# A change to a kernel

A Trainium2 kernel in raw Bass. Each change is traced through the code before it is run; then its result is given, and at the end why.

## The inputs

From the reference program:

~~~python
D_MODEL = 2048
BATCH = 1
SEQ = 512
DEPTH = 1
DEC_BATCH = 8
DEC_SEQ = 1
PAST_LEN = 2048
PAGE_SIZE = 128
D_POOL = D_MODEL // 2
POOL_WINDOWS = (2, 4, 8, 16)
N_POOL_GROUPS = len(POOL_WINDOWS)
POOL_GROUP = D_POOL // N_POOL_GROUPS
POOL_MAX = max(POOL_WINDOWS)
D_ATTN = D_MODEL - D_POOL
HEAD_DIM = 64
N_HEADS = D_ATTN // HEAD_DIM
DILATED_PATTERNS = ((128, 1), (512, 4), (2048, 16))
WIN_MAX = max(w for w, _ in DILATED_PATTERNS)
BAND_BLOCK = 128
D_IN = 2 * D_POOL + 4 * D_ATTN
RMS_EPS = 1e-6
kernel_name = 'hybrid_pool_dilated_swa_step'
_drawn_inputs = setup_inputs
def setup_inputs(seed: int = 0) -> dict:
    key = jax.random.key(seed)
    ks = jax.random.split(key, 12)
    l_win = min(WIN_MAX, PAST_LEN)
    f32 = jnp.float32
    return {
        'x_prompt': jax.random.normal(ks[0], (BATCH, SEQ, D_MODEL), f32),
        'x_sample': jax.random.normal(ks[1], (DEC_BATCH, DEC_SEQ, D_MODEL), f32),
        'state_pool': jax.random.normal(ks[2], (DEPTH, DEC_BATCH, POOL_MAX - 1, D_POOL), f32),
        'cache_k_win': jax.random.normal(ks[3], (DEPTH, DEC_BATCH, l_win, N_HEADS, HEAD_DIM), f32),
        'cache_v_win': jax.random.normal(ks[4], (DEPTH, DEC_BATCH, l_win, N_HEADS, HEAD_DIM), f32),
        'norm_g': 1.0 + 0.05 * jax.random.normal(ks[5], (DEPTH, D_MODEL), f32),
        'w_in': jax.random.normal(ks[6], (DEPTH, D_MODEL, D_IN), f32) * D_MODEL ** -0.5,
        'pool_w': jax.random.normal(ks[7], (DEPTH, N_POOL_GROUPS, POOL_GROUP, POOL_GROUP), f32) * POOL_GROUP ** -0.5,
        'pool_scale': 1.0 + 0.1 * jax.random.normal(ks[8], (DEPTH, D_POOL), f32),
        'w_out': jax.random.normal(ks[9], (DEPTH, D_POOL + D_ATTN, D_MODEL), f32) * (D_POOL + D_ATTN) ** -0.5,
        'final_norm_g': 1.0 + 0.05 * jax.random.normal(ks[10], (D_MODEL,), f32),
    }
def setup_inputs(seed=0):
    import zlib
    import numpy as np
    out = dict(_drawn_inputs(seed))
    spreads = {}
    factors = {}
    for name, (base, spread) in spreads.items():
        noise = np.random.default_rng([zlib.crc32(name.encode()), seed]).standard_normal(out[name].shape)
        drawn = base * np.exp(spread * noise) if base else spread * noise
        out[name] = __import__('jax').numpy.asarray(drawn.astype(out[name].dtype))
    for name, factor in factors.items():
        out[name] = (out[name] * factor).astype(out[name].dtype)
    return out
~~~

## The kernel

This version passes the check below. Parts that the changes do not touch are left out, as marked.

~~~python
from contextlib import ExitStack
import concourse.bass as bass
import numpy as np
from concourse import mybir
from concourse.alu_op_type import AluOpType as ALU
F32 = mybir.dt.float32
F32R = mybir.dt.float32r
ACT = mybir.ActivationFunctionType
AX_X = mybir.AxisListType.X
P = 128
D_MODEL = 2048
SEQ = 512
NB = 8
NT = SEQ + NB
# ... lines 15 to 22 left out
KT = D_MODEL // P
CHUNKS = ((0, 6), (6, 11), (11, 16))
CK = 6
SLOTS = 3
NCH = 18
COL_OF = (2048, 3072, 4096, 0, 1024, 5120)
QT = SEQ // P
SQ = 32
SQS = P // SQ
# ... lines 32 to 44 left out
OUT_K = (0, 1, 2, 3, 4, 5, 8, 9, 10, 11, 12, 6, 7, 13, 14, 15)
SPLIT_ORDER = (0, 1, 2, 11, 12, 15)
RELOADED = (0, 1, 2)
STAGED = (8, 9, 10, 3, 11, 12, 4, 5, 13, 14)
# ... lines 49 to 93 left out
C_ID, C_DIST, C_NLOG, C_SLOPE, C_SB, C_INV, C_IW, C_OWN, C_END = np.cumsum(
# ... lines 95 to 122 left out
def layer_step(nc, x_prompt, x_sample, state_pool, cache_k, cache_v, norm_g, w_in, pool_w,
               pool_scale, w_out, final_g, consts, y_prompt, y_sample, pool_state_p, k_win_p,
               v_win_p, pool_state_s, k_new, v_new):
    with ExitStack() as ctx:
# ... lines 127 to 130 left out
        def sem(name):
            return ctx.enter_context(nc.semaphore(name))
        xp = x_prompt.rearrange("b (t p) d -> (b p) t d", p=P)
        xs = x_sample.rearrange("b s d -> (b s) d")
        wi = w_in.rearrange("l (k p) e -> (l p) k e", p=P)
# ... lines 136 to 159 left out
        mov_hi = sb("mov_hi", [P, KT, NT], F32R)
        mov_lo = sb("mov_lo", [P, KT, NT], F32R)
# ... lines 162 to 166 left out
            def take(n):
                at[0] += n
                assert at[0] <= PARTS_R, at[0]
                return parts[:, at[0] - n:at[0]]
            return take
        take = part_carver()
        q_hl, k_hh, k_ll = take(SEQ), take(SEQ), take(SEQ)
        pt_hi, pt_lo = (take(QT * SEQ).rearrange("p (j x) -> p j x", j=QT) for _ in range(2))
        v_hl = take(QT * 4 * E).rearrange("p (j x) -> p j x", j=QT)
        pooled_hi, pooled_lo = (take(2 * NT).rearrange("p (c x) -> p c x", c=2) for _ in range(2))
        stg_hi, stg_lo = take(NT), take(NT)
        pw_hi, pw_lo = (take(512).rearrange("p (c d) -> p c d", c=2) for _ in range(2))
        take = part_carver()
        form_hi, form_lo = ({f: take(WING).rearrange("p (k x) -> p k x", k=KQ)
                             for f in FORMS} for _ in range(2))
        far_hi, far_lo = ([take(FORM) for _ in range(2)] for _ in range(2))
        w_raw = sb("w_raw", [P, SLOTS, CK, P])
        tab = sb("tab", [P, C_END])
        rstd_bc = sb("rstd_bc", [P, NT])
# ... lines 186 to 190 left out
        ident = tab[:, C_ID:C_ID + P]
        def carver():
            at = [0]
            def take(n):
                at[0] += n
                assert at[0] <= ARENA, at[0]
                return arena[:, at[0] - n:at[0]]
            return take
# ... lines 199 to 205 stand in the diff
        xg_smp = take(NB * KT)
        ss_x = take((QT + 1) * QT).rearrange("p (t c) -> p t c", t=QT + 1)
        take = carver()
        kk = take(POS * P)
        z_q = take(NT)
        st_nat = take(P)
        z_k, z_v = take(NT), take(NT)
        v_nat = z_v[:, 0:SEQ]
        pbuf = [take(SEQ), take(SEQ)]
        z_gp = [take(NT), take(NT)]
        z_ga = take(NT)
        lev = [take(LW) for _ in range(3)]
        nbias = take(SEQ)
        o_side = take(SEQ)
        attn = take(NT)
        th = take(NT)
        vv = take(POS * P)
        q_rep = take(P)
        row_sq = [take(SQ) for _ in range(3)]
# ... lines 225 to 229 left out
        part_st, part_t = take(2 * SQ), take(2 * SQ)
        away, share, share_sq = take(SQ), take(SQ), take(SQ)
        own_share = take(2 * NB)
        t16 = take(16)
        u_sq, k_sq = take(2 * SQ), take(SEQ)
        mix_in = [kk[:, NT * i:NT * i + NT] for i in range(5)] + [z_q]
        take = carver()
# ... lines 237 to 240 left out
        take = carver()
# ... lines 242 to 260 left out
        snap = {"w11": rstd_bc[:, 0:HT], "s1": rstd_bc[:, HT:NT], "s2": extra[:, FORM:FORM + HT],
# ... lines 262 to 266 left out
        b1 = arena[:, at:at + 4 * NT].rearrange("p (k x) -> p k x", k=KQ)
        at = 3208 + 7784
        b2 = arena[:, at:at + 4 * NT].rearrange("p (k x) -> p k x", k=KQ)
        nt1_raw, t3_raw = (arena[:, 3336 + WING * i:3336 + WING * i + WING].rearrange(
            "p (k x) -> p k x", k=KQ) for i in range(2))
        nt2_raw, t4_raw = b1[:, :, HT:NT], b2[:, :, 0:HT]
# ... lines 273 to 277 left out
        def pooled_at(pr):
            return lev[2 - pr // 2 % 2][:, 16:16 + NT]
# ... lines 280 to 283 left out
        least, den_s = part_st[:, 0:2], part_st[:, SQ:SQ + 2]
        least_all, total, r_total = (small[:, 2 * i:2 * i + 2] for i in range(3))
        pj = [[bank(f"pj{a}{b}") for b in range(2)] for a in range(2)]
        ps_s = bank("ps_s")
        ps_t = bank("ps_t")
# ... lines 289 to 299 stand in the diff
        first_hi, first_lo = sem("first_hi"), sem("first_lo")
        g_turned, g_ready, xg_done = sem("g_turned"), sem("g_ready"), sem("xg_done")
        sq_a, sq_p, sq_pm = sem("sq_a"), sem("sq_p"), sem("sq_pm")
        ss_done = sem("ss_done")
        g_in, tab_in, ps_in = sem("g_in"), sem("tab_in"), sem("ps_in")
        x_turned = sem("x_turned")
        x_hi_done = sem("x_hi_done")
        x_lo_done = sem("x_lo_done")
# ... lines 308 to 310 left out
        raw_in = [sem(f"raw_in{i}") for i in range(SLOTS)]
# ... lines 312 to 352 left out
        av_done = sem("av_done")
        av_sum = sem("av_sum")
# ... lines 355 to 361 stand in the diff
        m_hi_done, m_split = sem("m_hi_done"), sem("m_split")
        yt_done = sem("yt_done")
# ... lines 364 to 372 left out
        a_in, b_in, c_in, e_in = x_then_quarter[0:4]
        r_in = x_then_quarter[4:6]
# ... lines 375 to 377 left out
        link_out, met, c21_out = sem("link_out"), sem("met"), sem("c21_out")
# ... lines 379 to 420 left out
        def w_at(n):
# ... lines 422 to 425 left out
            return tuple(w[:, :, at:at + P] for w in w_both(c))
        def w_both(c):
# ... lines 428 to 433 left out
            return tuple(a[:, 0:HP * (hi - lo)].rearrange("p (k x) -> p k x", k=hi - lo)
                         for a in flat)
        def out_bank(d):
            return (ps_s, ps_o) if d == 2 else pj[1 if d in (1, KT - 1) else 0]
# ... lines 438 to 454 left out
            return {"a": a, "b": b, "c": pj[1][1], "d": pj[0][1]}
        def av_bank(pr):
# ... lines 457 to 462 stand in the diff
        block = ctx.enter_context(nc.Block())
        @block.sync
        def _(sp):
            def load_chunk(n):
                t, c = chunk_of(n)
                lo, hi = span_of(n)
                dst = w_raw[:, n % SLOTS, 0:hi - lo, :]
                if n >= SLOTS:
                    sp.wait_ge(w_lo_done, n - 2)
                if TAIL <= n < TAIL + SLOTS:
                    last = ("std2x", "std2y", "s4")[n - TAIL]
                    sp.wait_ge(unit_lo, RING_N[DUOS - 1, last] + 1)
                if n < IN_CHUNKS:
                    at = COL_OF[t] + P * (n // NCH)
                    sp.dma_start(dst, wi[:, lo:hi, at:at + P]).then_inc(raw_in[n % SLOTS], 16)
                    return
                cols = slice(P * t, P * t + P)
                if n >= TAIL and c > 0:
                    for at, k, m in (((0, 8, 5), (5, 6, 1)), ((0, 7, 1), (1, 13, 3)))[c - 1]:
                        sp.dma_start(dst[:, at:at + m, :],
                                     wo[:, k:k + m, cols]).then_inc(raw_in[n % SLOTS], 16)
                elif c == 2:
                    sp.dma_start(dst[:, 0:2, :], wo[:, 6:8, cols]).then_inc(raw_in[n % SLOTS], 16)
                    sp.dma_start(dst[:, 2:5, :], wo[:, 13:16, cols]).then_inc(raw_in[n % SLOTS], 16)
# ... lines 487 to 500 stand in the diff
                sp.dma_start(to, rows[t][:, :, P * pr:P * pr + P]).then_inc(done, 16)
            def spread_rows(pr, i):
# ... lines 503 to 509 left out
                for a in range(SQS):
                    sp.dma_start(to[:, SQ * a:SQ * a + SQ],
                                 row_sq[i][SQ * a:SQ * a + NB, :].unsqueeze(1).to_broadcast(
                                     [NB, PARTS, SQ])).then_inc(row_in[i], 16)
# ... lines 514 to 521 left out
            def reload(i):
                k = OUT_K[i]
# ... lines 524 to 528 left out
            def load_split(i):
                k = OUT_K[i]
                c = 0 if i < 6 else (1 if i < 11 else 2)
                sp.wait_ge(stg_st, 32 * len(STAGED))
                sp.wait_ge(w_used, IN_CHUNKS - 1 + c)
                sp.dma_start(mov_hi[:, i, :].bitcast(F32), hi_dram[k]).then_inc(mov_in[i], 16)
                sp.dma_start(mov_lo[:, i, :].bitcast(F32), lo_dram[k]).then_inc(mov_in[i], 16)
# ... lines 536 to 541 left out
            def load_res(d):
# ... lines 543 to 546 left out
                sp.dma_start(x_res[q][0:NB, SEQ:SEQ + P], xs[:, cols]).then_inc(xr_in[q], 16)
# ... lines 548 to 582 left out
            for step in range(STEPS):
# ... lines 584 to 601 left out
                for pr, j, p in due(step):
# ... lines 603 to 619 left out
                    if j == p.kn + 3:
                        sp.wait_ge(k_turned, pr + 1)
                        for a in range(SQS):
                            at = P * pr + SQ * a
                            sp.dma_start(k_sq_out[:, :, at:at + SQ],
                                         k_sq[SQ * a:SQ * a + SQ, :].rearrange(
                                             "p (c x) -> p c x", x=SQ)).then_inc(kv_st, 16)
# ... lines 627 to 683 left out
            for s, n in ((kv_st, KV_ST // 16 * PAIRS), (kn_st, PAIRS), (vn_st, PAIRS),
                         (us_st, SQS * PAIRS), (up_st, SQS * PAIRS), (hist_st, 1),
                         (pmix_st, len(RELOADED)), (stg_st, 2 * len(STAGED)),
                         *((y_st[q], OUT_ST[q] // 16 + SQS * ((KT - q) // 3)) for q in range(3)),
# ... lines 688 to 690 left out
        def _(pe):
            def keep_busy(n):
                for _ in range(n):
# ... lines 694 to 709 stand in the diff
                    pe.wait_ge(x_lo_done, k - 2)
                for t in range(QT):
                    tr = pe.transpose(x_banks[k % 4][:, P * t:P * t + P],
                                      x_nat[:, t, P * k:P * k + P], ident)
                tr.then_inc(x_turned, 1)
            def chunk(n):
# ... lines 716 to 735 left out
                for k in order:
                    if n == 0 and k in (0, 2):
                        pe.wait_ge(first_lo if k == 0 else w_lo_done, 1)
                    if n < 3:
# ... lines 740 to 746 stand in the diff
                    for i, (w, m) in enumerate(((whi, mov_hi), (whi, mov_lo), (wlo, mov_hi))):
                        for h in range(2):
                            own = slice(HT * h, HT * h + HT)
                            if n >= IN_CHUNKS:
                                own = (slice(0, HP), slice(HP, NT))[h]
# ... lines 752 to 762 stand in the diff
                            turn(ps_s[:, P * i:P * i + P], rstd[:, i:i + 1].to_broadcast([P, P]))
                        turn(ps_m[:, 0:NB], rstd[0:NB, QT:QT + 1].to_broadcast([NB, P]),
                             NB).then_inc(rs_turned, 1)
                mm.then_inc(w_used, 1)
            def half_chunk(d, c):
# ... lines 768 to 772 left out
                for k in range(lo, hi):
                    whi, wlo = (w[:, k - lo, :] for w in w_at(n))
                    for i, (w, m) in enumerate(((whi, mov_hi), (whi, mov_lo), (wlo, mov_hi))):
                        mm = pe.matmul(out_bank(d)[0][:, 0:HN], w, m[:, k, HP:NT],
# ... lines 777 to 779 left out
            def row_chunk(b, c):
                lo, hi = TAIL_CHUNKS[c]
                for k in range(lo, hi):
                    whi, wlo = (w[:, k - lo, :] for w in w_both(c))
                    for i, (m, w) in enumerate(((mov_hi, whi), (mov_lo, whi), (mov_hi, wlo))):
# ... lines 785 to 789 left out
            def turn(dst, src, n=P):
                return pe.transpose(dst, src, ident[0:n, 0:n])
# ... lines 792 to 806 left out
            def turn_p(pr, h, u):
# ... lines 808 to 813 left out
                for i, at in UNITS[u]:
                    for b in range(i + 1):
                        tr = turn(ps_t[:, at + P * b:at + P * b + P],
                                  pbuf[r % 2][:, at + P * b:at + P * b + P])
                tr.then_inc(p_turned, 1)
# ... lines 819 to 850 left out
            def attention(pr, j, p):
# ... lines 852 to 862 left out
                if j == 10:
# ... lines 864 to 870 left out
                    turn(ps_o[:, 0:n], st_nat[0:n, :], n).then_inc(st_t, 1)
                    for t in range(QT):
                        tr = turn(ps_m[:, P * t:P * t + P], z_v[:, P * t:P * t + P])
                    tr.then_inc(v_nat_t, 1)
# ... lines 875 to 911 left out
            def duo_step(p, k):
# ... lines 913 to 936 left out
                if k == 5:
                    pe.wait_ge(link_out, 4 * p + 4)
                    unit(p, "w22", "a", [form_x("t4")])
                    if p > 0:
                        pe.wait_ge(met, 4 * p)
# ... lines 942 to 950 stand in the diff
                    duo_step(*duo_at(step))
                if chunk_at(step) is not None and chunk_at(step) < TAIL:
# ... lines 953 to 955 left out
            def turn_half(d):
                q = d % 2
                rows_to, smp_to = ((ps_t, ps_m), (ps_s, ps_o))[q]
# ... lines 959 to 975 left out
        def _(act):
            def split_hi(n):
                t, c = chunk_of(n)
                lo, hi = span_of(n)
                act.wait_ge(raw_in[n % SLOTS], raw_count(n))
# ... lines 981 to 984 left out
                act.activation(w_at(n)[0][:, 0:hi - lo, :], w_raw[:, n % SLOTS, 0:hi - lo, :],
                               ACT.Copy).then_inc(w_hi_done, 1)
            def square_x(t):
                act.wait_ge(sq_p, 1)
                if t == 2:
# ... lines 990 to 1008 stand in the diff
                    split_hi(k // 5)
            def qk_hi(pr, h):
# ... lines 1011 to 1014 left out
                act.activation(q_hl[own, :], z_q[own, 0:SEQ], ACT.Copy).then_inc(qk_hi_done, 1)
                act.activation(k_hh[own, :], z_k[own, 0:SEQ], ACT.Copy).then_inc(qk_hi_done, 1)
                act.activation(k_hh[other, :], z_k[own, 0:SEQ], ACT.Copy).then_inc(qk_hi_done, 1)
# ... lines 1018 to 1024 left out
            def norm_unit(pr, h, u):
                for i, at in UNITS[u]:
# ... lines 1027 to 1029 left out
                    a = act.activation(pb_, pb_, ACT.Copy, scale=rden[:, i:i + 1])
                a.then_inc(normed, 1)
            def p_hi(pr, h, u):
# ... lines 1033 to 1035 left out
                for i, at in UNITS[u]:
                    a = act.activation(pt_hi[:, 0:i + 1, P * i:P * i + P],
                                       ps_t[:, at:at + P * (i + 1)].rearrange(
                                           "p (j x) -> p j x", j=i + 1), ACT.Copy)
# ... lines 1040 to 1057 left out
            def side(pr, h):
# ... lines 1059 to 1062 left out
                act.activation(o_side[own, :], ps_o[other, :], ACT.Copy).then_inc(side_done, 1)
            def early(pr, j, p):
# ... lines 1065 to 1080 left out
                if j == 11:
                    act.wait_ge(v_nat_t, pr + 1)
                    act.activation(v_nat, ps_m[:, :], ACT.Copy).then_inc(v_nat_c, 1)
# ... lines 1084 to 1087 left out
                    act.activation(
                        lev[0][:, 16 + SEQ:LW].rearrange("p (b s) -> p b s", b=NB)[:, :, 0:HIST],
                        ps_o[:, 0:NB * HIST].rearrange("p (b s) -> p b s", b=NB),
                        ACT.Copy).then_inc(st_c, 1)
                if j == 17:
# ... lines 1093 to 1095 left out
                    act.activation(pooled_hi[:, pr % 2, :], pooled_at(pr),
                                   ACT.Copy).then_inc(pooled_hi_done, 1)
            def stage_hi(k, src):
# ... lines 1099 to 1101 left out
                act.activation(stg_hi[:, :], src, ACT.Copy).then_inc(stg_hi_done, 1)
            def late(pr, j, p):
# ... lines 1104 to 1139 left out
                if j == 2 and pr % 2 == 1:
                    act.wait_ge(pw_in, 16 * (pr // 2) + 16)
                    act.activation(pw_hi[:, :, :], pw_raw, ACT.Copy).then_inc(pw_hi_done, 1)
# ... lines 1143 to 1161 left out
            def branch_hi(i):
# ... lines 1163 to 1171 left out
                act.activation(mov_hi[:, i, :], branch_tile(i), ACT.Copy).then_inc(m_hi_done, 1)
            def half_evict(d):
# ... lines 1174 to 1176 left out
                act.activation(y_sq[d % 3][:, 0:HN], out_bank(d)[0][:, 0:HN],
                               ACT.Copy).then_inc(half_out, 1)
# ... lines 1179 to 1188 left out
            def form_hi_of(f):
# ... lines 1190 to 1192 left out
                act.wait_ge(stg_st, 32 * len(STAGED))
                act.activation(form_hi[f], form_raw[f], ACT.Copy).then_inc(m_hi_done, 1)
            def unit_hi_of(p, u):
# ... lines 1196 to 1205 left out
                elif n == 0:
                    act.wait_ge(pv_done, 2 * PAIRS)
                    act.wait_ge(pool_mixed, PAIRS)
                    act.wait_ge(stg_st, 32 * len(STAGED))
# ... lines 1210 to 1213 left out
            def snapshot(p, u):
# ... lines 1215 to 1221 left out
                act.activation(snap[u], bank[:, 0:HT], ACT.Copy).then_inc(link_out, 1)
            def take_c21(p):
                act.wait_ge(unit_used, RING_N[p, "std2y"] + 1)
                act.wait_ge(yt_done, FIRST + 2 * p + 1)
                act.activation(both[:, 0:HT], duo_banks(p)["a"][:, 0:HT],
                               ACT.Copy).then_inc(c21_out, 1)
# ... lines 1228 to 1239 left out
            for step in range(STEPS):
                if step == 5:
                    act.wait_ge(rs_turned, 1)
                    act.activation(rstd_bc[:, 0:SEQ], ps_s[:, :], ACT.Copy)
                    act.activation(rstd_bc[:, SEQ:NT], ps_m[:, 0:NB], ACT.Copy).then_inc(rstd_in, 1)
# ... lines 1245 to 1251 left out
                if IN_CHUNKS + SEVEN - 2 <= step < IN_CHUNKS + AFTER:
                    for p, u in units_ahead(step):
                        unit_hi_of(p, u)
# ... lines 1255 to 1261 stand in the diff
                if step == 2:
                    square_x(1)
                if step == 3:
# ... lines 1265 to 1301 left out
            for lo, hi in zip(Y_AT, Y_AT[1:-1] + (LAST,)):
                act.activation(y[:, 3, lo:hi], y[:, 3, lo:hi], ACT.Copy,
                               scale=rstd[:, 3:4]).then_inc(f_out_a, 1)
            for b in range(2):
# ... lines 1306 to 1312 left out
                for lo, hi in zip(ROW_AT[2:], ROW_AT[3:]):
                    act.activation(y[:, b, lo:hi], y[:, b, lo:hi], ACT.Copy,
                                   scale=rstd[:, b:b + 1]).then_inc(f_out_a, 1)
                if b == 0:
                    act.activation(y_s[0:NB, 0:LAST], y_s[0:NB, 0:LAST], ACT.Copy,
                                   scale=rstd[0:NB, QT:QT + 1]).then_inc(f_out_a, 1)
            lo, hi = ROW_AT[2:4]
            act.wait_ge(f_out_a, 7)
# ... lines 1321 to 1326 stand in the diff
                pool.tensor_tensor(junk_p[:, cols], x_nat[:, 3, cols], x_nat[:, 3, cols],
                                   ALU.mult).then_inc(sq_pm, 1)
            pool.dma_start(tab[:, P:C_END], consts[:, P:C_END]).then_inc(tab_in, 16)
# ... lines 1330 to 1334 left out
            def send_k_row(pr):
                pool.wait_ge(row_in[1], 16 * SQS * (pr + 1))
                pool.dma_start(kn_out[:, P * pr:P * pr + P], kk[0:P:PARTS, new_pos]).then_inc(kn_st, 16)
            def send_v_row(pr):
                pool.wait_ge(row_in[2], 16 * SQS * (pr + 1))
                pool.dma_start(vn_out[:, P * pr:P * pr + P], vv[0:P:PARTS, new_pos]).then_inc(vn_st, 16)
            def send_split(k):
                pool.wait_ge(stg_split, STAGED.index(k) + 1)
                pool.dma_start(hi_dram[k], stg_hi[:, :].bitcast(F32)).then_inc(stg_st, 16)
                pool.dma_start(lo_dram[k], stg_lo[:, :].bitcast(F32)).then_inc(stg_st, 16)
            def send_u(pr):
                pool.wait_ge(u_turned, pr + 1)
                for a in range(SQS):
                    cols = slice(P * pr + SQ * a, P * pr + SQ * a + SQ)
                    lo, hi = SQ * a, SQ * a + SQ
                    pool.dma_start(pss_out[:, HIST - 1, cols],
                                   u_sq[lo:lo + NB, SQ:2 * SQ]).then_inc(us_st, 16)
                    pool.dma_start(psp_out[:, cols], u_sq[hi - HIST:hi, 0:SQ]).then_inc(up_st, 16)
            def send_turned(pr, h, u):
                pool.wait_ge(p_turned, 6 * pr + 3 * h + u + 1)
                rows = p_dram[6 * pr + 3 * h + u, 0:UNIT_N[u]].rearrange("(b c) q -> c b q", c=SQ)
                for a in range(SQS):
                    own = slice(SQ * a, SQ * a + SQ)
                    pool.dma_start(rows[:, :, own], turn_slot(u)[own, :].rearrange(
                        "p (b r) -> p b r", r=SQ)).then_inc(y_st[TURN_SLOT[u]], 16)
# ... lines 1360 to 1380 left out
            def send_tile(d):
                pool.wait_ge(yt_done, d + 1)
                rows = y_dram[d].rearrange("(c r) x -> r c x", r=SQ)
                for a in range(SQS):
                    own = slice(SQ * a, SQ * a + SQ)
                    pool.dma_start(rows[:, :, own], y_sq[d % 3][own, :].rearrange(
                        "p (c x) -> p c x", x=SQ)).then_inc(y_st[d % 3], 16)
# ... lines 1388 to 1390 left out
        def _(dve):
# ... lines 1392 to 1402 left out
            def split_lo(n):
# ... lines 1404 to 1407 left out
                dve.tensor_tensor(to_lo[:, 0:hi - lo, :], w_raw[:, n % SLOTS, 0:hi - lo, :],
                                  to_hi[:, 0:hi - lo, :].bitcast(F32),
                                  ALU.subtract).then_inc(w_lo_done, 1)
            dve.memset(mov_lo[:, KT - 1, 0:HT].bitcast(F32), 0.0).then_inc(blank, 1)
            dve.memset(stat[:, :], 0.0)
            dve.sem_inc(tile_out, 2)
# ... lines 1414 to 1433 stand in the diff
                    dve.tensor_tensor(w_lo[:, 0, own, :], w_raw[:, 0, own, :],
                                      w_hi[:, 0, own, :].bitcast(F32),
                                      ALU.subtract).then_inc(first_lo if k == 0 else w_lo_done, 1)
                if k in (5, 10):
                    split_lo(k // 5)
            def take_tile(n, a, dsts, scale=1.0):
                dve.wait_ge(w_used, n + 2)
                for i, (dst, h, c0, c1) in enumerate(dsts):
# ... lines 1442 to 1445 left out
            def whole(z):
                return [(z[:, 0:HT], 0, 0, HT), (z[:, HT:NT], 1, 0, HT)]
            def qk_lo(pr, h):
# ... lines 1449 to 1451 left out
                dve.tensor_tensor(q_hl[other, :], z_q[own, 0:SEQ], q_hl[own, :].bitcast(F32),
                                  ALU.subtract)
                for i, dst in enumerate((own, other)):
                    dve.wait_ge(qk_hi_done, n + 2 + i)
                    o = dve.tensor_tensor(k_ll[dst, :], z_k[own, 0:SEQ], k_hh[own, :].bitcast(F32),
                                          ALU.subtract)
# ... lines 1458 to 1505 left out
            def head_out(pr, h):
                own, other = own_other(h)
                if h == 0 and pr > 0:
                    dve.wait_ge(stg_split, STAGED.index(PAIRS + pr - 1) + 1)
# ... lines 1510 to 1512 left out
            def keys(pr, t):
                lo, hi = POS_AT[t]
                dve.wait_ge(k_in, 48 * pr + 48)
                dve.wait_ge(row_in[0], 16 * SQS * (pr + 1))
                if t == 2:
                    dve.wait_ge(row_in[1], 16 * SQS * (pr + 1))
# ... lines 1519 to 1535 left out
            def values(pr, t):
# ... lines 1537 to 1539 left out
                if t == 2:
                    dve.wait_ge(row_in[2], 16 * SQS * (pr + 1))
# ... lines 1542 to 1570 left out
            def turn_rows(pr, i):
                z = (z_q, z_k, z_v)[i]
                dve.wait_ge(tile_out, 6 * pr + 3 + i)
                if pr > 0:
                    dve.wait_ge(row_in[i], 16 * SQS * pr)
                dve.transpose(row_sq[i].rearrange("p (a b) -> p a b", b=NB),
                              z[:, SEQ:NT].unsqueeze(1).to_broadcast(
                                  [P, SQ // NB, NB])).then_inc(row_turned[i], 1)
            def part_least(pr):
# ... lines 1580 to 1586 left out
                dve.tensor_tensor(by_seq(away), mins, spread(least_all),
                                  ALU.subtract).then_inc(away_done, 1)
# ... lines 1589 to 1642 left out
            def split_pooled(pr):
                dve.wait_ge(pooled_hi_done, pr + 1)
                dve.tensor_tensor(pooled_lo[:, pr % 2, :], pooled_at(pr),
                                  pooled_hi[:, pr % 2, :].bitcast(F32),
                                  ALU.subtract).then_inc(pooled_split, 1)
            def branch_lo(i):
                dve.wait_ge(m_hi_done, after_split(i))
                dve.tensor_tensor(mov_lo[:, i, :], branch_tile(i), mov_hi[:, i, :].bitcast(F32),
                                  ALU.subtract).then_inc(m_split, 1)
            def early(pr, j, p):
# ... lines 1653 to 1675 left out
                if j == 15:
                    if pr >= 2 and pr - 2 in STAGED:
                        dve.wait_ge(stg_split, STAGED.index(pr - 2) + 1)
# ... lines 1679 to 1709 left out
            def stage_lo(k, src):
                dve.wait_ge(stg_hi_done, STAGED.index(k) + 1)
                dve.tensor_tensor(stg_lo[:, :], src, stg_hi[:, :].bitcast(F32),
                                  ALU.subtract).then_inc(stg_split, 1)
            def late(pr, j, p):
# ... lines 1715 to 1757 left out
                if j == 2 and pr % 2 == 1:
                    dve.wait_ge(pw_hi_done, pr // 2 + 1)
                    dve.tensor_tensor(pw_lo[:, :, :], pw_raw, pw_hi[:, :, :].bitcast(F32),
                                      ALU.subtract).then_inc(pw_split, 1)
# ... lines 1762 to 1770 left out
                if j == p.ur:
                    dve.wait_ge(tile_out, 6 * pr + 6)
                    if pr > 0:
                        dve.wait_ge(us_st, 16 * SQS * pr)
                        dve.wait_ge(up_st, 16 * SQS * pr)
                    dve.transpose(u_sq[:, 0:SQ], lev[0][:, 16 + SEQ - SQ:16 + SEQ])
                    dve.transpose(u_sq[:, SQ:2 * SQ].rearrange("p (a b) -> p a b", b=NB),
                                  lev[0][:, 31 + SEQ:LW:16].unsqueeze(1).to_broadcast(
                                      [P, SQ // NB, NB])).then_inc(u_turned, 1)
# ... lines 1780 to 1783 left out
                if j == 16:
# ... lines 1785 to 1794 left out
                    dve.scalar_tensor_tensor(out=pooled[:, SEQ:NT], in0=total[:, samp],
                                             scalar=iw, in1=lev[0][:, samp], op0=ALU.mult,
                                             op1=ALU.subtract).then_inc(mean_done, 1)
                    dve.wait_ge(mean_done, 3 * pr + 2)
                    dve.tensor_tensor(pooled[:, 0:16], t16, lev[0][:, 16:32],
                                      ALU.subtract).then_inc(mean_done, 1)
# ... lines 1801 to 1818 left out
            def turn_out(d):
# ... lines 1820 to 1828 left out
                dve.transpose(to[:, SEQ:SEQ + SQ].rearrange("p (a b) -> p a b", b=NB),
                              hi[:, HP:HN].unsqueeze(1).to_broadcast(
                                  [P, SQ // NB, NB])).then_inc(yt_done, 1)
            def add_res(d):
                q = d % 3
                if d == 0:
                    for s, n in ((kn_st, 1), (vn_st, 1), (us_st, SQS), (up_st, SQS)):
# ... lines 1836 to 1839 left out
                op = ALU.subtract if d >= FIRST and (d - FIRST) % 2 == 1 else ALU.add
# ... lines 1841 to 1852 left out
            def whole_x(i):
                own = slice(KQ * i, KQ * i + KQ)
# ... lines 1855 to 1866 stand in the diff
            def form_sums(i):
                lo, hi = slice(0, HT), slice(HT, NT)
                if i == 0:
# ... lines 1870 to 1872 left out
                    dve.tensor_tensor(nt1_raw, b1[:, :, lo], b1[:, :, hi],
                                      ALU.subtract).then_inc(form_sum, 1)
                    dve.tensor_tensor(t3_raw, b2[:, :, hi], b1[:, :, hi],
                                      ALU.subtract).then_inc(form_sum, 1)
                    return
                dve.wait_ge(form_sum, 4)
                dve.scalar_tensor_tensor(out=nt2_raw, in0=t3_raw, scalar=-1.0, in1=b1[:, :, lo],
                                         op0=ALU.mult, op1=ALU.subtract).then_inc(form_sum, 1)
                dve.wait_ge(form_sum, 5)
                dve.scalar_tensor_tensor(out=t4_raw, in0=nt2_raw, scalar=-1.0, in1=b2[:, :, lo],
                                         op0=ALU.mult, op1=ALU.subtract).then_inc(form_sum, 1)
            def form_lo_of(f):
                dve.wait_ge(m_hi_done, len(SPLIT_ORDER) + FORMS.index(f) + 1)
                dve.tensor_tensor(form_lo[f], form_raw[f], form_hi[f].bitcast(F32),
                                  ALU.subtract).then_inc(m_split, 1)
            def unit_lo_of(p, u):
# ... lines 1889 to 1891 left out
                if u[0:4] == "std2":
                    dve.scalar_tensor_tensor(out=lo, in0=raw_of[u], scalar=-1.0,
                                             in1=hi.bitcast(F32), op0=ALU.mult,
                                             op1=ALU.subtract).then_inc(unit_lo, 1)
                else:
                    dve.tensor_tensor(lo, raw_of[u], hi.bitcast(F32),
                                      ALU.subtract).then_inc(unit_lo, 1)
# ... lines 1899 to 1922 left out
            def turn_both(d):
# ... lines 1924 to 1926 left out
                dve.transpose(to[:, SEQ:SEQ + SQ].rearrange("p (a b) -> p a b", b=NB),
                              both[:, SEQ:NT].unsqueeze(1).to_broadcast(
                                  [P, SQ // NB, NB])).then_inc(yt_done, 1)
# ... lines 1930 to 1934 left out
            def duo_out(p, k):
                if k == 1 and p > 0:
                    dve.wait_ge(c21_out, p)
                    meet(p - 1, both[:, HT:NT], duo_banks(p - 1)["d"], "s3", "std2y")
# ... lines 1939 to 1942 left out
                if k == 5 and p < DUOS:
# ... lines 1944 to 1946 left out
                    meet(p, both[:, HT:NT], banks["c"], "s2", "s4")
                    dve.wait_ge(met, 4 * p + 3)
                    turn_both(FIRST + 2 * p)
            for step in range(STEPS):
# ... lines 1951 to 1964 left out
                for d in range(KT - 2):
                    if step == done_at(d) + 1 and d < FIRST:
                        turn_out(d)
                    if step == added_at(d):
                        add_res(d)
                if step == 2:
                    dve.wait_ge(sq_pm, XP)
                    dve.tensor_reduce(ss_x[:, 3, 0:1], junk_p, AX_X, ALU.add).then_inc(ss_done, 1)
                if step == 3:
                    dve.wait_ge(sq_a, 3)
                    dve.wait_ge(ss_done, 1)
                    dve.tensor_reduce(ss, ss_x, AX_X, ALU.add).then_inc(ss_done, 1)
# ... lines 1977 to 2107 left out
~~~

## The check

Each version is built for the chip and then run in the instruction-level simulator with its race detector on. The run must end, and the outputs must be finite and agree with the reference within bounds. A version can fail by a data race, a semaphore race, a deadlock, NaN or inf, wrong values, a read of memory that it has not written, or a refusal by the build. The simulator fills memory that was never written with NaN and refuses most reads of bytes that still belong to an earlier tile.

## Change 1, to the kernel above

~~~diff
--- before.py
+++ after.py
@@ -199,7 +199,7 @@
         take = carver()
         x_nat = take(QT * D_MODEL).rearrange("p (t d) -> p t d", t=QT)
         x_smp = take(D_MODEL)
-        junk_a = [take(SEQ) for _ in range(2)]
+        smp_blk, smp_t = take(SEQ), take(SEQ)
         junk_l = [take(D_MODEL), x_smp]
         junk_p = take(D_MODEL)
         g_rows, g_t = take(P), take(KT)
@@ -289,11 +289,14 @@
         ps_o = bank("ps_o")
         ps_m = bank("ps_m")
         x_banks = (pj[1][0], pj[1][1], ps_s, ps_t)
-        x_cols = tuple(P * k for k in (0, 2, 4, 6, 10, 13, 16))
-        x_part = (0,) * 2 + (1,) * 2 + (2,) * 2 + (3,) * 4 + (4,) * 3 + (5,) * 3
+        x_at = (0, 1, 2, 4, 6, 8, 10, 13, 16)
+        x_cols = tuple(P * k for k in x_at)
         XP = len(x_cols) - 1
-        x_then_quarter = [sem(f"x_then_quarter{i}") for i in range(XP)]
-        x_in = x_then_quarter
+        x_part = tuple(c for c in range(XP) for _ in range(x_at[c], x_at[c + 1]))
+        x_then_quarter = [sem(f"x_then_quarter{i}") for i in range(6)]
+        mov_in = {i: sem(f"mov_in{i}") for i, k in enumerate(OUT_K) if k in STAGED}
+        x_in = x_then_quarter + [mov_in[3], mov_in[4]]
+        first_in = mov_in[5]
         X_IN = 16
         xs_in, id_in = sem("xs_in"), sem("id_in")
         blank = sem("blank")
@@ -355,7 +358,6 @@
         attn_gated, mixed = sem("attn_gated"), sem("mixed")
         pmix_st = sem("pmix_st")
         stg_hi_done, stg_split, stg_st = sem("stg_hi_done"), sem("stg_split"), sem("stg_st")
-        mov_in = {i: sem(f"mov_in{i}") for i, k in enumerate(OUT_K) if k in STAGED}
         kn_st, vn_st, us_st, up_st = sem("kn_st"), sem("vn_st"), sem("us_st"), sem("up_st")
         kv_st, hist_st = sem("kv_st"), sem("hist_st")
         mix_back = [sem(f"mix_back{i}") for i in range(len(RELOADED))]
@@ -457,6 +459,8 @@
             return ps_o if pr < PAIRS - 1 else ps_m
         def pv_at(p, h):
             return p.s[h] + (6 if p is FINAL else 9)
+        def mov_count(i):
+            return 32 + 16 * (i in (3, 4, 5))
         def own_other(h):
             return slice(E * h, E * h + E), slice(E * (1 - h), E * (1 - h) + E)
         samp = slice(31 + SEQ, LW, 16)
@@ -487,14 +491,23 @@
                 else:
                     at = OUT_K[lo]
                     sp.dma_start(dst, wo[:, at:at + hi - lo, cols]).then_inc(raw_in[n % SLOTS], 16)
-            sp.dma_start(ident, consts[:, C_ID:C_ID + P]).then_inc(id_in, 16)
-            sp.dma_start(g_rows[0:KT, :], norm_g[0].rearrange("(k p) -> k p", p=P)).then_inc(g_in, 16)
-            sp.dma_start(x_smp[0:NB, :], xs).then_inc(xs_in, 16)
-            for c in range(XP):
+            def load_x(c):
                 cols = slice(x_cols[c], x_cols[c + 1])
                 sp.dma_start(x_nat[:, :, cols], xp[:, :, cols]).then_inc(x_in[c], 16)
-                if c % 2 == 0:
-                    load_chunk(c // 2)
+            load_x(0)
+            sp.dma_start(ident, consts[:, C_ID:C_ID + P]).then_inc(id_in, 16)
+            sp.dma_start(w_raw[:, 0, 0:2, :], wi[:, 0:2, COL_OF[0]:COL_OF[0] + P]).then_inc(first_in, 16)
+            load_x(1)
+            sp.dma_start(w_raw[:, 0, 2:CK, :],
+                         wi[:, 2:CK, COL_OF[0]:COL_OF[0] + P]).then_inc(raw_in[0], 16)
+            for c in (2, 3, 4):
+                load_x(c)
+            load_chunk(1)
+            for c in (5, 6):
+                load_x(c)
+            load_chunk(2)
+            load_x(7)
+            sp.dma_start(x_smp[0:NB, :], xs).then_inc(xs_in, 16)
             def load_past(dst, rows, pr, t, done):
                 lo = POS_AT[t][0]
                 to = dst[:, P * lo:P * (lo + POS_T[t])].rearrange("p (s x) -> p s x", x=P)
@@ -694,16 +707,11 @@
                     pe.matmul(ps_s[:, 0:HT], mov_lo[:, KT - 1, 0:P], mov_lo[:, KT - 1, 0:HT],
                               start=True, stop=True)
             pe.wait_ge(blank, 1)
-            keep_busy(11)
+            keep_busy(7)
             pe.wait_ge(id_in, 16)
             pe.wait_ge(g_in, 16)
             pe.transpose(ps_m[:, 0:KT], g_rows[0:KT, :], ident[0:KT, 0:KT]).then_inc(g_turned, 1)
             keep_busy(2)
-            pe.wait_ge(xs_in, 16)
-            for k in range(KT):
-                tr = pe.transpose(ps_o[:, NB * k:NB * k + NB], x_smp[0:NB, P * k:P * k + P],
-                                  ident[0:NB, 0:NB])
-            tr.then_inc(g_turned, 1)
             def turn_x(k):
                 pe.wait_ge(x_in[x_part[k]], 16)
                 if k >= 4:
@@ -740,7 +748,7 @@
                         pe.wait_ge(x_lo_done, k + 2)
                     if n >= IN_CHUNKS and t < 3:
                         if k in mov_in:
-                            pe.wait_ge(mov_in[k], 32)
+                            pe.wait_ge(mov_in[k], mov_count(k))
                         else:
                             pe.wait_ge(m_split, after_split(k))
                     whi, wlo = (w[:, k - lo, :] for w in w_at(n))
@@ -752,11 +760,11 @@
                             mm = pe.matmul(dst[h][:, 0:own.stop - own.start], w, m[:, k, own],
                                            start=(k == 0 and i == 0),
                                            stop=(c == 2 and k == KT - 1 and i == 2))
-                    if n == 0 and k == 1:
-                        for i in range(2, 6):
-                            turn_x(i)
-                    if n < 3 and 2 <= k < KT - 4:
-                        turn_x(k + 4)
+                    if n == 0 and k in (1, 2):
+                        turn_x(2 * k)
+                        turn_x(2 * k + 1)
+                    if n < 3 and 3 <= k < KT - 3:
+                        turn_x(k + 3)
                     if n == 5 and k == 13:
                         pe.wait_ge(rs_done, 4)
                         for i in range(QT):
@@ -942,9 +950,10 @@
                     rest(p, "std2x", "ad", first="d")
             for step in range(STEPS):
                 if step == 0:
-                    for k in range(2):
-                        turn_x(k)
-                    keep_busy(8)
+                    turn_x(0)
+                    keep_busy(3)
+                    turn_x(1)
+                    keep_busy(2)
                     pe.sem_inc(w_used, 1)
                 if duo_at(step) in [(p, k) for p in range(DUOS) for k in range(DUO_STEPS)] + [
                         (DUOS, 0)]:
@@ -990,19 +999,26 @@
                     act.wait_ge(sq_a, 1)
                 act.activation(junk_l[t % 2], x_nat[:, t, :], ACT.Square,
                                accum_out=ss_x[:, t, 0:1]).then_inc(sq_a, 1)
+            act.dma_start(g_rows[0:KT, :], norm_g[0].rearrange("(k p) -> k p", p=P)).then_inc(g_in, 16)
+            act.wait_ge(xs_in, 1)
+            smp = xs.rearrange("b (k q c) -> q b k c", q=SQS, c=SQ)
+            for a in range(SQS):
+                act.dma_start(smp_blk[SQ * a:SQ * a + NB, :].rearrange("b (k c) -> b k c", c=SQ),
+                              smp[a]).then_inc(xs_in, 16)
             act.wait_ge(cleared, 1)
             act.activation(stat[:, 36:37], stat[:, 35:36], ACT.Sqrt)
             act.wait_ge(g_ready, 1)
-            act.wait_ge(xg_done, 1)
-            act.activation(mov_hi[:, :, SEQ:NT], xg_smp.rearrange("p (k b) -> p k b", k=KT),
-                           ACT.Copy).then_inc(x_hi_done, 1)
             for k in range(KT):
                 act.wait_ge(x_turned, k + 1)
                 act.activation(mov_hi[:, k, 0:SEQ], x_banks[k % 4][:, :], ACT.Copy,
                                scale=g_t[:, k:k + 1]).then_inc(x_hi_done, 1)
+                if k == 0:
+                    act.wait_ge(xg_done, 1)
+                    act.activation(mov_hi[:, :, SEQ:NT], xg_smp.rearrange("p (k b) -> p k b", k=KT),
+                                   ACT.Copy).then_inc(x_hi_done, 1)
                 if k < 2:
                     own = slice(0, 2) if k == 0 else slice(2, CK)
-                    act.wait_ge(raw_in[0], 16)
+                    act.wait_ge(first_in if k == 0 else raw_in[0], 16)
                     act.activation(w_hi[:, 0, own, :], w_raw[:, 0, own, :],
                                    ACT.Copy).then_inc(first_hi if k == 0 else w_hi_done, 1)
                 if k in (5, 10):
@@ -1255,7 +1271,7 @@
                 if duo_at(step):
                     duo_late(*duo_at(step))
                 if step == 1:
-                    act.wait_ge(g_turned, 2)
+                    act.wait_ge(xs_in, 1 + 16 * (SQS + 1))
                     act.activation(x_smp[0:NB, :], x_smp[0:NB, :], ACT.Square,
                                    accum_out=ss_x[0:NB, QT, 0:1]).then_inc(sq_p, 1)
                     square_x(0)
@@ -1321,6 +1337,7 @@
             act.dma_start(yp[:, 1, lo:hi], y[:, 1, lo:hi]).then_inc(f_st, 16)
         @block.gpsimd
         def _(pool):
+            pool.memset(smp_blk, 0.0).then_inc(xs_in, 1)
             for c in range(XP):
                 pool.wait_ge(x_in[c], 16)
                 cols = slice(x_cols[c], x_cols[c + 1])
@@ -1414,20 +1431,23 @@
             dve.memset(ss_x, 0.0).then_inc(cleared, 1)
             dve.wait_ge(g_turned, 1)
             dve.tensor_copy(g_t, ps_m[:, 0:KT]).then_inc(g_ready, 1)
+            dve.wait_ge(xs_in, 1 + 16 * SQS)
+            dve.transpose(smp_t, smp_blk).then_inc(g_turned, 1)
             dve.wait_ge(g_turned, 2)
             dve.wait_ge(g_ready, 1)
             xg = xg_smp.rearrange("p (k b) -> p k b", k=KT)
-            dve.tensor_tensor(xg, ps_o[:, 0:NB * KT].rearrange("p (k b) -> p k b", k=KT),
+            dve.tensor_tensor(xg, smp_t.rearrange("p (k c) -> p k c", c=SQ)[:, :, 0:NB],
                               g_t.unsqueeze(2).to_broadcast([P, KT, NB]), ALU.mult).then_inc(xg_done, 1)
-            dve.wait_ge(x_hi_done, 1)
-            dve.tensor_tensor(mov_lo[:, :, SEQ:NT], xg, mov_hi[:, :, SEQ:NT].bitcast(F32),
-                              ALU.subtract).then_inc(x_lo_done, 1)
             for k in range(KT):
-                dve.wait_ge(x_hi_done, k + 2)
+                dve.wait_ge(x_hi_done, k + 1 + (k > 0))
                 dve.scalar_tensor_tensor(out=mov_lo[:, k, 0:SEQ], in0=x_banks[k % 4][:, :],
                                          scalar=g_t[:, k:k + 1],
                                          in1=mov_hi[:, k, 0:SEQ].bitcast(F32), op0=ALU.mult,
                                          op1=ALU.subtract).then_inc(x_lo_done, 1)
+                if k == 0:
+                    dve.wait_ge(x_hi_done, 2)
+                    dve.tensor_tensor(mov_lo[:, :, SEQ:NT], xg, mov_hi[:, :, SEQ:NT].bitcast(F32),
+                                      ALU.subtract).then_inc(x_lo_done, 1)
                 if k < 2:
                     own = slice(0, 2) if k == 0 else slice(2, CK)
                     dve.wait_ge(first_hi if k == 0 else w_hi_done, 1)
@@ -1855,12 +1875,12 @@
                 if i == 0:
                     for r in (0, 1, 2):
                         dve.wait_ge(m_split, after_split(r))
-                    dve.wait_ge(mov_in[3], 32)
+                    dve.wait_ge(mov_in[3], mov_count(3))
                     dve.wait_ge(pooled_split, PAIRS)
                     dve.wait_ge(o_done, 2 * PAIRS)
                 else:
                     for r in range(KQ, 2 * KQ):
-                        dve.wait_ge(mov_in[r], 32)
+                        dve.wait_ge(mov_in[r], mov_count(r))
                     dve.wait_ge(av_sum, PAIRS)
                 dve.tensor_tensor((b1, b2)[i], mov_hi[:, own, :].bitcast(F32),
                                   mov_lo[:, own, :].bitcast(F32), ALU.add).then_inc(form_sum, 1)
~~~

### Trace

1. Inventory, in the diff's order.
   - `junk_a` becomes `smp_blk, smp_t`, the same 2×512 columns.
   - `x_at` gives eight x pieces. `x_in` is six `x_then_quarter` semaphores plus `mov_in[3]` and `mov_in[4]`; `first_in = mov_in[5]`. The `mov_in` creation moves up.
   - `mov_count(i)` is added.
   - The SP prologue is reordered, chunk 0 is split in two, and `x_smp` goes last.
   - PE: 7 warmups, the sample transposes and their `xs_in` wait are removed, `mov_count` is used, and `turn_x` is rescheduled.
   - ACT: it issues `g_rows` and four `smp_blk` DMAs on `xs_in`, the sample hi copy moves after tile 0, there is a `first_in` wait, and a wait of `1 + 16 * (SQS + 1)`.
   - Pool: memset of `smp_blk`, incrementing `xs_in` by 1.
   - DVE: transpose into `smp_t`, `xg` from it, and the sample lo moves after tile 0.
   - `whole_x` uses `mov_count`.

2. Piece map. `x_at` = 0,1,2,4,6,8,10,13,16 gives XP = 8 and `x_part` = 0,1,2,2,3,3,4,4,5,5,6,6,6,7,7,7, sixteen entries. Tile 10 is in columns 10 to 13, piece 6, which is correct. SP calls `load_x` for 0, 1, 2–4, 5, 6 and 7, so all eight are loaded once.

3. Do the borrowed semaphores keep their counts? `OUT_K[3..5]` = 3, 4, 5, all in `STAGED`, so the keys exist. `mov_in[3]` gets 16 from `load_x(6)`, then 32 from `load_split`: 48, matching `mov_count`. The same holds for 4 and 5. Can the later increments reach the waits for 16? `load_split` first waits `stg_st` for 320 and `w_used`, far behind the startup waits of PE, ACT and Pool. The six `x_then_quarter` semaphores still get 16 each from x.

4. Chunk 0. `w_raw[:, 0, 0:2]` increments `first_in`, and `2:CK` increments `raw_in[0]` by 16. ACT at k = 0 waits `first_in` and reads 0:2; at k = 1 it waits `raw_in[0]` and reads 2:6. DVE follows `first_hi` and `w_hi_done`. Each read has its own arrival, and `raw_in[0]` keeps its former total.

5. PE transposes. Step 0 turns tiles 0 and 1; k = 1 turns 2,3; k = 2 turns 4,5; k = 3..12 turns 6..15. All sixteen are turned once and in order. Matmul k = 4 needs tile 4, turned at k = 2; k = 6 needs tile 6, turned at k = 3; k = 15 needs tile 15, turned at k = 12. No cycle appears. `keep_busy` writes `ps_s`, while tile 2, the first x tile in that bank, is turned afterwards by the same engine.

6. Hi/lo counts. ACT: tile 0 → 1, samples → 2, tile k → k+2. DVE waits `k + 1 + (k > 0)`: 1 at k = 0, 3 at k = 1, 17 at k = 15. `x_lo_done` goes tile 0 → 1, samples → 2, tile 1 → 3. PE's `k + 2` at k = 0 is 2, covering both halves. `turn_x(4)` waits for 2, past tile 0's reads of its bank. These counts agree.

7. Sample layout. `smp[a]` puts x[b, 128k+32a+c] at row 32a+b, column 32k+c. The 32×32 block transpose (the Trainium skill's VectorE page: independent blocks) puts it at row 32a+c, column 32k+b. Viewing `smp_t` as (k c) and taking 0:NB gives the desired value. The other rows of `smp_blk` are the memset's zeros. The operands are fp32 in SBUF. `g_turned` 1 comes from PE, and DVE waits for it before its own transpose raises it to 2, so that pair is ordered.

8. Now `xs_in`. Increments:
   - Pool: `pool.memset(smp_blk, 0.0).then_inc(xs_in, 1)`.
   - ACT: four DMAs of 16, after `act.wait_ge(xs_in, 1)`.
   - SP: `sp.dma_start(x_smp[0:NB, :], xs).then_inc(xs_in, 16)`.

   What orders SP's against the rest? The prologue of SP has no wait: `load_chunk(1)` and `load_chunk(2)` have n < SLOTS and n < TAIL. Nothing ties the x_smp DMA to the memset, the ACT DMAs or the DVE wait.

9. ACT's wait for 1: meant for the memset. SP's increments meet it too, and then the ACT DMAs could write `smp_blk` while the memset is still outstanding. By order alone this wait has two possible suppliers.

10. DVE's wait: `dve.wait_ge(xs_in, 1 + 16 * SQS)` = 65, with a total of 81. Intended: 1 + 4×16. Also possible: 1 + three ACT DMAs (48) + x_smp (16) = 65, with the fourth quarter absent; `dve.transpose(smp_t, smp_blk)` would then read bytes still being written. The Trainium skill's DMA page warns of exactly this: DMAs in flight sharing one semaphore fill each other's count, and completion is not FIFO. Being late in SP's queue is issue timing only. The ACT wait for 81 is the full total and is sound.

11. Remaining places. `square_x` and the `x_smp` square run after all of ACT's `x_turned` waits, which imply every `x_in`. `junk_l[1]` overlays `x_smp`, and ACT squares `x_smp` before `square_x(1)`. Whether hidden lines use `junk_a` is not shown. The removed PE wait on `xs_in` guarded only the removed reads.

12. Weighing. Counts, layout and schedule elsewhere close. The fault is `xs_in`: two partial waits, for 1 and 65, can be met by SP's unordered 16. It is structural, present whatever the timing, and is met in the prologue. In the simulator's likely timing the data may well be correct, so the values would survive; the detector's objection would be about the semaphore, with the `smp_blk` data race as its consequence. The forecast is a semaphore race.

Verdict before the run: it fails with a semaphore race (chance of passing: 9 in 100).

### Result

The version failed with a semaphore race.

~~~text
SemaphoreRace: SP (I-65) increments semaphore 116:xs_in from 65 to 81 and is not ordered after Activation (I-8261)'s wait for it >= 1, which can be met by Pool (I-10151) (incremented it to 1) and also by this update: on hardware the wait may pass after either.
~~~

## Trying a fix

Steps 8 to 10 found it: SP (I-65) raises `xs_in` from 65 to 81 unordered after Activation (I-8261)'s wait for 1, meant for Pool (I-10151). SP must issue `x_smp` only after all 65 counts; this also protects DVE's wait for 65, without another semaphore.

~~~diff
--- before.py
+++ after.py
@@ -508,4 +508,5 @@
             load_chunk(2)
             load_x(7)
+            sp.wait_ge(xs_in, 1 + 16 * SQS)
             sp.dma_start(x_smp[0:NB, :], xs).then_inc(xs_in, 16)
             def load_past(dst, rows, pr, t, done):
~~~

Before SP's increment only the memset and the four ACT DMAs can supply 65, so SP's 16 is ordered after everything that the waits for 1 and 65 count. The total stays 81. No cycle arises: Pool's memset and ACT's DMAs need nothing from SP. The main risk is a second fault, such as a reuse of the old `junk_a` columns in left-out lines or a borrowed `mov_in` count; the printed counts close. Chance of passing: 85 in 100.

The patched version passed the check.

The run confirms that the patched version passes; it was not run on a chip. The patch cures the fault but gives up an overlap: `x_smp`, and whatever SP queues behind it, now waits for the four sample DMAs. "SP must issue `x_smp` only after all 65 counts" is too strong: a separate semaphore for `x_smp`, with ACT's later wait changed to match, could also do.

## Why change 1 failed

By the simulator's rule for counted waits, an uncounted increment is safe when ordered after the wait or after the increments it counted. Before the change, SP's 16 was the only printed increment of `xs_in`, and PE waited for all of it.

On a chip, had `x_smp` landed first, ACT's DMAs could have written beside the memset, whose zeros could wipe sample data. That corruption was not run.

The trace in hindsight. The forecast was right. Steps 8 and 9 decided it, by listing the three sources of `xs_in`, finding no order on SP and naming the wait that the message reports. Step 10 named a second partial wait, DVE's for 65, which the message does not report; the patched version orders SP's increment after all that this wait counts too. Step 11 left hidden uses of `junk_a` open; the patched version keeps the replacement and passes, which settles that for the simulator. Its last sentence is false: the removed PE wait also stood behind ACT's square of `x_smp`, through ACT's old wait `act.wait_ge(g_turned, 2)`. The change replaces that guard with ACT's wait for 81, which step 10 rightly calls sound. The remark in step 12 that values would likely survive was not tested.

To carry over. When a DMA is moved late in a queue or a new engine's increment joins its semaphore, list every increment and check each wait below the full total: a source ordered neither after that wait nor after the updates meant to meet it can meet it in their place.
